# A change to a kernel

A Trainium2 kernel in Tile for eight cores. Each change is traced through the code before it is run; then its result is given, and at the end why.

## The inputs

From the reference program:

~~~python
D_MODEL = 1024
BATCH = 1
SEQ = 512
DEPTH = 4
N_MIXERS = 3
HEAD_DIM = 64
N_HEADS = D_MODEL // HEAD_DIM
Q_BLOCK = 128
NSA_KV_GROUPS = 4
NSA_CMP_LEN = 32
NSA_CMP_STRIDE = 16
NSA_CMP_HIDDEN = 256
NSA_SEL_LEN = 64
NSA_TOP_N = 16
NSA_WINDOW = 512
NSA_IN_DIM = N_HEADS * HEAD_DIM + 6 * NSA_KV_GROUPS * HEAD_DIM + 3 * N_HEADS
SB_IN_DIM = 3 * N_HEADS * HEAD_DIM
SWA_KV_HEADS = 2
SWA_WINDOW = 128
SWA_IN_DIM = (N_HEADS + 2 * SWA_KV_HEADS) * HEAD_DIM
D_FF = 2816
CONV_WIDTH = 3
RMS_EPS = 1e-6
NEG_INF = -1e30
SEL_FORCE = 1e4
N_NSA_LAYERS = (DEPTH + 2) // 3
N_SB_LAYERS = (DEPTH + 1) // 3
N_SWA_LAYERS = DEPTH // 3
kernel_name = "hybrid_nsa_stickbreak_swasink_convffn"
_drawn_inputs = setup_float32
def setup_float32(seed: int = 0) -> dict:
    key = jax.random.key(0)
    ks = jax.random.split(key, 20)
    f32 = jnp.float32
    hd = N_HEADS * HEAD_DIM
    def nrm(k, shape, fan_in):
        return jax.random.normal(k, shape, f32) * fan_in ** -0.5
    return {
        'x': jax.random.normal(ks[0], (BATCH, SEQ, D_MODEL), f32),
        'norm_g': 1.0 + 0.1 * jax.random.normal(ks[1], (DEPTH, 4, D_MODEL), f32),
        'nsa_w_in': nrm(ks[2], (N_NSA_LAYERS, D_MODEL, NSA_IN_DIM), D_MODEL),
        'nsa_cmp_pos': 0.1 * jax.random.normal(ks[3], (N_NSA_LAYERS, 2, NSA_CMP_LEN, HEAD_DIM), f32),
        'nsa_cmp_w1': nrm(ks[4], (N_NSA_LAYERS, 2, NSA_CMP_LEN * HEAD_DIM, NSA_CMP_HIDDEN), NSA_CMP_LEN * HEAD_DIM),
        'nsa_cmp_w2': nrm(ks[5], (N_NSA_LAYERS, 2, NSA_CMP_HIDDEN, HEAD_DIM), NSA_CMP_HIDDEN),
        'nsa_w_out': nrm(ks[6], (N_NSA_LAYERS, hd, D_MODEL), hd),
        'sb_w_in': nrm(ks[7], (N_SB_LAYERS, D_MODEL, SB_IN_DIM), D_MODEL),
        'sb_w_out': nrm(ks[8], (N_SB_LAYERS, hd, D_MODEL), hd),
        'swa_w_in': nrm(ks[9], (N_SWA_LAYERS, D_MODEL, SWA_IN_DIM), D_MODEL),
        'swa_sinks': 0.5 * jax.random.normal(ks[10], (N_SWA_LAYERS, N_HEADS), f32),
        'swa_w_out': nrm(ks[11], (N_SWA_LAYERS, hd, D_MODEL), hd),
        'ffn_w_up': nrm(ks[12], (DEPTH, D_MODEL, 2 * D_FF), D_MODEL),
        'ffn_conv_w': nrm(ks[13], (DEPTH, CONV_WIDTH, 2 * D_FF), CONV_WIDTH),
        'ffn_conv_b': 0.02 * jax.random.normal(ks[14], (DEPTH, 2 * D_FF), f32),
        'ffn_w_down': nrm(ks[15], (DEPTH, D_FF, D_MODEL), D_FF),
    }
def setup_float32(seed=0):
    import zlib
    import numpy as np
    out = dict(_drawn_inputs(seed))
    spreads = {}
    factors = {}
    for name, (base, spread) in spreads.items():
        noise = np.random.default_rng([zlib.crc32(name.encode()), seed]).standard_normal(out[name].shape)
        drawn = base * np.exp(spread * noise) if base else spread * noise
        out[name] = jnp.asarray(drawn.astype(out[name].dtype))
    for name, factor in factors.items():
        out[name] = (out[name] * factor).astype(out[name].dtype)
    return out
def setup_inputs():
    return {k: jnp.asarray(v).astype(jnp.bfloat16) for k, v in setup_float32(0).items()}
~~~

## The kernel

This version passes the check below.

~~~python
import ml_dtypes
import numpy as np
import concourse.bass as bass
from concourse import mybir
BF = mybir.dt.bfloat16
F32 = mybir.dt.float32
ACTF = mybir.ActivationFunctionType
OP = mybir.AluOpType
AX = mybir.AxisListType
RG = [list(range(8))]
NEG = -1.0e30
D, S, H, DH, FF = 1024, 512, 16, 64, 2816
FC = FF // 8
EPS = 1e-6
JP = [128, 128, 96]
def input_shard_spec():
    return {"x": (None, ("core_a", "core_b", "hbm"), None)}
def _host_tables():
    p = np.arange(128)
    x = np.arange(512)
    ident = np.eye(128, dtype=np.float32)
    pair = (p[:, None] % 64 == p[None, :] % 64).astype(np.float32)
    mdiag = np.where(p[None, :] >= p[:, None], 0.0, NEG)
    mstrict = np.where(p[None, :] > p[:, None], 0.0, NEG)
    mlow = np.where(p[None, :] < p[:, None], 0.0, NEG)
    ntri = np.where(p[:, None] >= p[None, :], -1.0, 0.0)
    n = np.arange(32)
    cmpm = np.where(x[None, :] >= 16 * n[:, None] + 31, 0.0, NEG)
    cmpm[31] = NEG
    cmpm = np.concatenate([cmpm, np.zeros((96, 512))], 0)
    bfc = np.concatenate([ident, mdiag, mstrict, mlow, ntri, cmpm], 1).astype(np.float32)
    f32c = pair.astype(np.float32)
    slopes = 2.0 ** (-8.0 * np.arange(1, 17) / 16)
    core = np.zeros((8, 128, 1600), np.float32)
    for c in range(8):
        for hh in range(2):
            s = slopes[2 * c + hh]
            b = np.where(x[None, :] - 384 <= p[:, None], s * (x[None, :] - 384.0), NEG)
            core[c, :, hh * 512:(hh + 1) * 512] = b
            y = np.arange(256)
            dist = 128 + p[:, None] - y[None, :]
            w = np.where((dist >= 0) & (dist < 128), s * (y[None, :] - 128.0), NEG)
            core[c, :, 1024 + hh * 256:1024 + (hh + 1) * 256] = w
            o = 1536 + hh * 16
            for j in range(4):
                core[c, :, o + j] = s * (128 * j + p)
                core[c, :, o + 4 + j] = -s * 128 * j
            core[c, :32, o + 8] = s * (16 * n + 31)
    t = np.arange(512).reshape(4, 128).T
    cb = np.zeros((8, 128, 2, 4, 32), np.float32)
    for c in range(8):
        for hh in range(2):
            s = slopes[2 * c + hh]
            cb[c, :, hh] = np.where(t[:, :, None] >= (16 * n + 31)[None, None, :], s * (16 * n + 31.0)[None, None, :], NEG)
    cb[..., 31] = NEG
    return bfc, f32c, core, cb.reshape(8, 128, 256)
def kernel(tc, ins, outs):
    nc = tc.nc
    out = outs[0]
    V, A, P, T, SP = nc.vector, nc.scalar, nc.gpsimd, nc.tensor, nc.sync
    from contextlib import ExitStack
    es = ExitStack()
    with es:
        const = es.enter_context(tc.sbuf_pool(name="const", bufs=1))
        wp = es.enter_context(tc.sbuf_pool(name="wp", bufs=1))
        st = es.enter_context(tc.sbuf_pool(name="st", bufs=1))
        land = es.enter_context(tc.sbuf_pool(name="land", bufs=1))
        psum = es.enter_context(tc.psum_pool(name="psum", bufs=8))
        def ps(shape=None, dt=F32):
            return psum.tile(shape or [128, 512], dt, name="ps", tag="ps")
        A.preload_act_table_set("natural_log_exp_and_others")
        pid = SP.partition_id()
        bfc_h, f32c_h, core_h, cb_h = _host_tables()
        t_bfc = nc.inline_tensor(bfc_h.astype(ml_dtypes.bfloat16), name="t_bfc")
        t_pair = nc.inline_tensor(f32c_h, name="t_pair")
        t_core = nc.inline_tensor(core_h, name="t_core")
        t_cb = nc.inline_tensor(cb_h, name="t_cb")
        xb = const.tile([128, 512], BF, name="xb")
        for hf in range(2):
            SP.dma_start(out=xb[hf * 64:(hf + 1) * 64, :], in_=ins["x"][0, :, hf * 512:(hf + 1) * 512])
        pair = const.tile([128, 128], F32, name="pair")
        SP.dma_start(out=pair[:], in_=t_pair[:, :])
        def load_g(l):
            g = wp.tile([128, 4, 512], BF, name="g", tag="g", bufs=2)
            for hf in range(2):
                src = ins["norm_g"][l, :, hf * 512:(hf + 1) * 512]
                SP.dma_start(out=g[hf * 64:(hf + 1) * 64, :, :], in_=src.unsqueeze(0).broadcast_to([64, 4, 512]))
            return g
        gts = {0: load_g(0)}
        bfc = const.tile([128, 1152], BF, name="bfc")
        SP.dma_start(out=bfc[:], in_=t_bfc[:, :])
        ident = bfc[:, 0:128]
        mdiag = bfc[:, 128:256]
        mstrict = bfc[:, 256:384]
        mlow = bfc[:, 384:512]
        ntri = bfc[:, 512:640]
        cmpm = bfc[:, 640:1152]
        nones = const.tile([128, 128], BF, name="nones")
        V.memset(nones[:], -1.0)
        def wslice(w, c0, n, nm, j=None):
            a = w[j, :, c0] if j is not None else w[:, c0]
            return a.rearrange("(k p) c -> p k c", p=128)
        def load_nsa_in(j):
            w = wp.tile([128, 8, 646], BF, name="w_in", tag="w_in", bufs=1)
            W = ins["nsa_w_in"]
            kv = [1024 + t * 256 + (pid // 2) * 64 for t in range(6)]
            def ld(dst0, src0, n):
                SP.dma_start(out=w[:, :, dst0:dst0 + n],
                             in_=W[j, :, bass.ds(src0, n)].rearrange("(k p) c -> p k c", p=128))
            ld(0, pid * 128, 128)
            ld(128, pid * 128 + 64, 64)
            ld(192, pid * 128, 64)
            ld(256, kv[2], 64)
            ld(320, kv[4], 64)
            ld(384, kv[0], 64)
            ld(448, kv[1], 64)
            ld(512, kv[3], 64)
            ld(576, kv[5], 64)
            ld(640, 2560 + pid * 6, 6)
            return w
        def load_nsa_cmp(j):
            w1 = wp.tile([128, 32, 256], BF, name="w1", tag="w1", bufs=1)
            for c in range(2):
                SP.dma_start(out=w1[c * 64:(c + 1) * 64, :, :],
                             in_=ins["nsa_cmp_w1"][j, c].rearrange("(l d) h -> d l h", d=64))
            w2 = wp.tile([128, 2, 2, 64], BF, name="w2", tag="w2", bufs=1)
            for c in range(2):
                SP.dma_start(out=w2[:, c, :, :], in_=ins["nsa_cmp_w2"][j, c].rearrange("(m p) d -> p m d", p=128))
            pos = wp.tile([32, 128], BF, name="pos", tag="pos", bufs=1)
            for c in range(2):
                SP.dma_start(out=pos[:, c * 64:(c + 1) * 64], in_=ins["nsa_cmp_pos"][j, c])
            return w1, w2, pos
        def load_sb_in():
            w = wp.tile([128, 8, 384], BF, name="w_in", tag="w_in", bufs=1)
            for t in range(3):
                SP.dma_start(out=w[:, :, t * 128:(t + 1) * 128],
                             in_=ins["sb_w_in"][0, :, bass.ds(t * 1024 + pid * 128, 128)].rearrange("(k p) c -> p k c", p=128))
            return w
        def load_swa_in():
            w = wp.tile([128, 8, 320], BF, name="w_in", tag="w_in", bufs=1)
            W = ins["swa_w_in"]
            kg = (pid // 4) * 64
            for d0, s0, n in [(0, pid * 128, 128), (128, 1024 + kg, 64), (192, 1024 + kg, 64), (256, 1152 + kg, 64)]:
                SP.dma_start(out=w[:, :, d0:d0 + n], in_=W[0, :, bass.ds(s0, n)].rearrange("(k p) c -> p k c", p=128))
            return w
        def load_wo(W, j):
            w = wp.tile([128, 8, 1024], BF, name="wo", tag="wo", bufs=1)
            SP.dma_start(out=w[:], in_=W[j].rearrange("(k p) c -> p k c", p=128))
            return w
        def load_up(l):
            w = wp.tile([128, 8, 2, FC], BF, name="wup", tag="wup", bufs=1)
            for gv in range(2):
                SP.dma_start(out=w[:, :, gv, :],
                             in_=ins["ffn_w_up"][l, :, bass.ds(gv * FF + pid * FC, FC)].rearrange("(k p) c -> p k c", p=128))
            return w
        def load_down(l):
            ws = []
            W = ins["ffn_w_down"][l].rearrange("(r q) c -> q r c", q=FC)
            for j in range(3):
                w = wp.tile([128, 8, 1024], BF, name="wd", tag="wd", bufs=3)
                n = JP[j]
                SP.dma_start(out=w[0:n, :, :], in_=W[j * 128:j * 128 + n])
                ws.append(w)
            return ws
        w_in0 = load_nsa_in(0)
        cmp0 = load_nsa_cmp(0)
        core = const.tile([128, 1600], F32, name="core")
        SP.dma_start(out=core[:], in_=t_core[bass.ds(pid, 1)].rearrange("o p f -> (o p) f"))
        cbt = const.tile([128, 2, 4, 32], F32, name="cbt")
        SP.dma_start(out=cbt[:].rearrange("p a b c -> p (a b c)"), in_=t_cb[bass.ds(pid, 1)].rearrange("o p f -> (o p) f"))
        bm = [core[:, hh * 512:(hh + 1) * 512] for hh in range(2)]
        bsw = [core[:, 1024 + hh * 256:1024 + (hh + 1) * 256] for hh in range(2)]
        col = [core[:, 1536 + hh * 16:1536 + (hh + 1) * 16] for hh in range(2)]
        wo0 = load_wo(ins["nsa_w_out"], 0)
        cp = const.tile([16, 2, FC], BF, name="cp")
        for gv in range(2):
            SP.dma_start(out=cp[0:12, gv, :], in_=ins["ffn_conv_w"][:, :, bass.ds(gv * FF + pid * FC, FC)].rearrange("l k c -> (l k) c"))
            SP.dma_start(out=cp[12:16, gv, :], in_=ins["ffn_conv_b"][:, bass.ds(gv * FF + pid * FC, FC)])
        snk = const.tile([128, 2], BF, name="snk")
        SP.dma_start(out=snk[:], in_=ins["swa_sinks"][0:1, bass.ds(pid * 2, 2)].broadcast_to([128, 2]))
        sink = const.tile([128, 2], F32, name="sink")
        V.tensor_copy(sink[:], snk[:])
        cpt = const.tile([128, 2, 3, 16], F32, name="cpt")
        for gv in range(2):
            for j in range(3):
                n = JP[j]
                pt = ps([128, 16], BF)
                T.transpose(pt[0:n, :], cp[:, gv, j * 128:j * 128 + n], ident[0:16, 0:16])
                V.tensor_copy(cpt[0:n, gv, j, :], pt[0:n, :])
        ag = [[land.tile([128, 8, 8, 64], BF, name=f"ag{k}")] for k in range(2)]
        aa = [land.tile([128, 8, 64], BF, name=f"aa{k}") for k in range(2)]
        fa = [[land.tile([128, 8, 64], BF, name=f"fa{k}_{j}") for j in range(3)] for k in range(2)]
        fin = ag[0][0][:].rearrange("p r k f -> p r (k f)")
        shared = [b[0][:] for b in ag] + [b[:] for b in aa] + [t[:] for b in fa for t in b]
        cc = es.enter_context(tc.collective(replica_groups=RG, shared_outs=shared, sems=40))
        semi = [0]
        def exchange(dst, src, **kw):
            s = cc.sems[semi[0]]
            semi[0] += 1
            inc = cc.remote_dma_broadcast_einops(dst, src, remote_sem=s, **kw)
            cc.wait_inc(s, inc, acquire=[dst])
        h = st.tile([128, 512], F32, name="h", tag="h", bufs=2)
        V.tensor_copy(h[:], xb[:])
        def small(shape, nm, dt=F32):
            return st.tile(shape, dt, name=nm, tag=nm, bufs=2)
        def sumsq(src):
            junk = st.tile([128, 512], BF, name="sqj", tag="sqj", bufs=1)
            ss = small([128, 1], "ss")
            A.activation(junk[:], src, ACTF.Square, accum_out=ss[:])
            return ss
        eps_t = const.tile([128, 1], F32, name="eps_t")
        V.memset(eps_t[:], EPS)
        nag = [0]
        def prenorm_gather(h, g_ap):
            ss = sumsq(h[:])
            hg = st.tile([128, 512], BF, name="hg", tag="hg", bufs=2)
            V.tensor_tensor(hg[:], h[:], g_ap, OP.mult)
            pr = ps([128, 64])
            T.matmul(pr[:], lhsT=ss[:].to_broadcast([128, 128]), rhs=pair[:, 0:64], start=True, stop=True)
            ln = small([128, 64], "ln64")
            A.activation(ln[:], pr[:], ACTF.Ln, bias=eps_t[:], scale=1.0 / D)
            rs = small([128, 64], "rs64")
            A.activation(rs[:], ln[:], ACTF.Exp, scale=-0.5)
            pt = ps([128, 4, 2, 64], BF)
            for c in range(4):
                T.transpose(pt[:, c, :, :].rearrange("p a b -> p (a b)"), hg[:, c * 128:(c + 1) * 128], ident)
            hs = st.tile([128, 8, 64], BF, name="hs", tag="hs", bufs=2)
            for hf in range(2):
                V.tensor_tensor(hs[:, hf * 4:(hf + 1) * 4, :], pt[:, :, hf, :],
                                rs[:].unsqueeze(1).broadcast_to([128, 4, 64]), OP.mult)
            buf = ag[nag[0] % 2][0]
            nag[0] += 1
            exchange(buf[:], hs[:], repeat="R p k f -> S p R k f")
            return buf
        def postnorm(u, h, g_ap):
            ss = sumsq(u[:])
            ug = st.tile([128, 512], F32, name="ug", tag="ug", bufs=1)
            V.tensor_tensor(ug[:], u[:], g_ap, OP.mult)
            pr = ps([128, 1])
            T.matmul(pr[:], lhsT=pair[:], rhs=ss[:], start=True, stop=True)
            ln = small([128, 1], "ln1")
            A.activation(ln[:], pr[:], ACTF.Ln, bias=eps_t[:], scale=1.0 / D)
            rs = small([128, 1], "rs1")
            A.activation(rs[:], ln[:], ACTF.Exp, scale=-0.5)
            hn = st.tile([128, 512], F32, name="h", tag="h", bufs=2)
            V.scalar_tensor_tensor(hn[:], ug[:], rs[:], h[:], OP.mult, OP.add)
            return hn
        def proj_cm(hb, w, c0, n, toks=True):
            o = ps()
            for k in range(8):
                T.matmul(o[0:n, :], lhsT=w[:, k, c0:c0 + n], rhs=hb[:, :, k, :], start=(k == 0), stop=(k == 7))
            return o
        def proj_tm(hb, w, c0, n, i):
            o = ps()
            for k in range(8):
                for r in range(2):
                    T.matmul(o[r * 64:(r + 1) * 64, 0:n], lhsT=hb[:, 2 * i + r, k, :], rhs=w[:, k, c0:c0 + n],
                             start=(k == 0), stop=(k == 7))
            return o
        def act_tile(nm, shape, dt=BF, bufs=1):
            return st.tile(shape, dt, name=nm, tag=nm, bufs=bufs)
        def max_cols(Sps, bias, m):
            junk = st.tile([128, 512], BF, name="mxj", tag="mxj", bufs=2)
            n = Sps.shape[-1]
            V.tensor_tensor_reduce(junk[:, 0:n], Sps, bias, 1.0, -1.0e29, OP.add, OP.max, m)
        def out_proj(oT, wo, cnt):
            dst = aa[cnt % 2]
            exchange(dst[:], oT[:], rearrange="R p (S f) -> S p R f", sizes={"f": 64})
            u = ps()
            for r in range(8):
                for hf in range(2):
                    T.matmul(u[hf * 64:(hf + 1) * 64, :], lhsT=dst[:, r, :], rhs=wo[:, r, hf * 512:(hf + 1) * 512],
                             start=(r == 0), stop=(r == 7))
            return u
        def softmax_T(q, kT, vaug, j_keys, negm, sb, tag, mask, O, nb):
            pass
        def nsa(hb, w, cmpw, wo, cnt):
            w1, w2, pos = cmpw
            qT = act_tile("qT", [128, 512])
            qsT = act_tile("qsT", [128, 512])
            kT = act_tile("kT", [128, 512])
            cT = act_tile("cT", [128, 512])
            pc = proj_cm(hb, w, 384, 128)
            V.tensor_copy(cT[:], pc[:])
            pq = proj_cm(hb, w, 0, 128)
            A.mul(qT[:], pq[:], 0.125)
            pk = proj_cm(hb, w, 256, 128)
            A.copy(kT[:], pk[:])
            pqs = proj_cm(hb, w, 128, 128)
            A.mul(qsT[:], pqs[:], 0.125)
            vS = act_tile("vS", [128, 4, 65])
            vW = act_tile("vW", [128, 4, 65])
            V.memset(vS[:, :, 64:65], 1.0)
            V.memset(vW[:, :, 64:65], 1.0)
            gt = act_tile("gt", [128, 4, 6], F32)
            for i in range(4):
                pv = proj_tm(hb, w, 512, 134, i)
                V.tensor_copy(vS[:, i, 0:64], pv[:, 0:64])
                V.tensor_copy(vW[:, i, 0:64], pv[:, 64:128])
                A.activation(gt[:, i, :], pv[:, 128:134], ACTF.Exp, scale=-1.0)
            V.tensor_scalar(gt[:], gt[:], 1.0, None, OP.add)
            V.reciprocal(gt[:], gt[:])
            posT = act_tile("posT", [128, 32], BF)
            pp = ps([128, 32], BF)
            T.transpose(pp[:], pos[:], ident[0:32, 0:32])
            V.tensor_copy(posT[:], pp[:])
            flat = act_tile("flat", [128, 32, 31])
            for lo in range(2):
                win = cT[:, 0:496].rearrange("p (n l) -> p l n", l=16) if lo == 0 else cT[:, 16:512].rearrange("p (n l) -> p l n", l=16)
                V.tensor_tensor(flat[:, lo * 16:(lo + 1) * 16, :], win,
                                posT[:, lo * 16:(lo + 1) * 16].unsqueeze(2).broadcast_to([128, 16, 31]), OP.add)
            hid_ps = [ps([128, 2, 32]) for _ in range(2)]
            for m in range(2):
                for l in range(32):
                    for c in range(2):
                        T.matmul(hid_ps[c][:, m, 0:31], lhsT=w1[c * 64:(c + 1) * 64, l, m * 128:(m + 1) * 128],
                                 rhs=flat[c * 64:(c + 1) * 64, l, :], start=(l == 0), stop=(l == 31))
            hid = act_tile("hid", [128, 2, 2, 32])
            he = act_tile("he", [128, 2, 2, 32], F32)
            for c in range(2):
                A.activation(he[:, c, :, 0:31], hid_ps[c][:, :, 0:31], ACTF.Exp, scale=-1.0)
                V.tensor_scalar(he[:, c, :, 0:31], he[:, c, :, 0:31], 1.0, None, OP.add)
                V.reciprocal(he[:, c, :, 0:31], he[:, c, :, 0:31])
                V.tensor_tensor(hid[:, c, :, 0:31], hid_ps[c][:, :, 0:31], he[:, c, :, 0:31], OP.mult)
            pck = ps([64, 32])
            pcv = ps([32, 64])
            for m in range(2):
                T.matmul(pck[:, 0:31], lhsT=w2[:, 0, m, :], rhs=hid[:, 0, m, 0:31], start=(m == 0), stop=(m == 1))
            for m in range(2):
                T.matmul(pcv[0:31, :], lhsT=hid[:, 1, m, 0:31], rhs=w2[:, 1, m, :], start=(m == 0), stop=(m == 1))
            ckT = act_tile("ckT", [64, 32])
            V.tensor_copy(ckT[:, 0:31], pck[:, 0:31])
            cv = act_tile("cv", [32, 65])
            V.memset(cv[:, 64:65], 1.0)
            V.tensor_copy(cv[0:31, 0:64], pcv[0:31, :])
            qsrc = {(0, 1): qT[0:64], (1, 1): qsT[0:64], (0, 2): qsT[64:128], (1, 2): qT[64:128],
                    (0, 0): qT[0:64], (1, 0): qsT[0:64]}
            ksrc = {1: kT[0:64], 2: kT[64:128]}
            PT = {}
            for hh in range(2):
                for b in (1, 2):
                    q, k = qsrc[hh, b], ksrc[b]
                    m = small([128, 4], "m4")
                    for i in range(4):
                        sp_ = ps()
                        n = (i + 1) * 128
                        T.matmul(sp_[:, 0:n], lhsT=q[:, i * 128:(i + 1) * 128], rhs=k[:, 0:n], start=True, stop=True)
                        max_cols(sp_[:, 0:n], bm[hh][:, 512 - n:512], m[:, i:i + 1])
                    nm = small([128, 4], "nm4", BF)
                    V.scalar_tensor_tensor(nm[:], m[:], -1.0, col[hh][:, 4:8], OP.mult, OP.add)
                    pts = []
                    for j in range(4):
                        tp = ps()
                        n = 512 - 128 * j
                        T.matmul(tp[:, 0:n], lhsT=k[:, j * 128:(j + 1) * 128], rhs=q[:, j * 128:512], start=True, stop=False)
                        T.matmul(tp[:, 0:128], lhsT=ident, rhs=mdiag, start=False, stop=False)
                        for i in range(j, 4):
                            T.matmul(tp[:, (i - j) * 128:(i - j + 1) * 128], lhsT=nm[:, i:i + 1].to_broadcast([128, 128]),
                                     rhs=ident, start=False, stop=(i == 3))
                        pt = st.tile([128, n], BF, name=f"pt{j}", tag=f"pt{j}", bufs=4)
                        A.activation(pt[:], tp[:, 0:n], ACTF.Exp, bias=col[hh][:, j:j + 1])
                        pts.append(pt)
                    PT[hh, b] = pts
            for hh in range(2):
                q = qsrc[hh, 0]
                m = small([128, 4], "m4")
                sp_ = ps([128, 4, 32])
                for i in range(4):
                    T.matmul(sp_[:, i, 0:31], lhsT=q[:, i * 128:(i + 1) * 128], rhs=ckT[:, 0:31], start=True, stop=True)
                for i in range(4):
                    max_cols(sp_[:, i, 0:31], cbt[:, hh, i, 0:31], m[:, i:i + 1])
                nm = small([128, 4], "nm4", BF)
                V.tensor_scalar(nm[:], m[:], -1.0, None, OP.mult)
                tp = ps()
                T.matmul(tp[0:31, :], lhsT=ckT[:, 0:31], rhs=q, start=True, stop=False)
                T.matmul(tp[0:31, :], lhsT=ident[0:31, 0:31], rhs=cmpm[0:31, :], start=False, stop=False)
                for i in range(4):
                    T.matmul(tp[0:31, i * 128:(i + 1) * 128], lhsT=nm[:, i:i + 1].to_broadcast([128, 31]), rhs=ident,
                             start=False, stop=(i == 3))
                pt = st.tile([32, 512], BF, name="ptc", tag="ptc", bufs=2)
                A.activation(pt[0:31, :], tp[0:31, :], ACTF.Exp, bias=col[hh][0:31, 8:9])
                PT[hh, 0] = pt
            oT = act_tile("oT", [128, 512])
            po = ps()
            for i in range(4):
                O = ps([128, 6, 65])
                for hh in range(2):
                    T.matmul(O[:, hh * 3, :], lhsT=PT[hh, 0][0:31, i * 128:(i + 1) * 128], rhs=cv[0:31, :], start=True, stop=True)
                    for b, v in ((1, vS), (2, vW)):
                        for j in range(i + 1):
                            T.matmul(O[:, hh * 3 + b, :], lhsT=PT[hh, b][j][:, (i - j) * 128:(i - j + 1) * 128],
                                     rhs=v[:, j, :], start=(j == 0), stop=(j == i))
                cf = small([128, 6], "cf")
                V.tensor_scalar(cf[:], O[:, :, 64], 1e-30, None, OP.max)
                V.reciprocal(cf[:], cf[:])
                V.tensor_tensor(cf[:], cf[:], gt[:, i, :], OP.mult)
                on = st.tile([128, 3, 2, 64], BF, name="on", tag="on", bufs=2)
                V.tensor_tensor(on[:].rearrange("p b h d -> p h b d"), O[:, :, 0:64].rearrange("p (h b) d -> p h b d", h=2),
                                cf[:].rearrange("p (h b) -> p h b", h=2).unsqueeze(3).broadcast_to([128, 2, 3, 64]), OP.mult)
                for b in range(3):
                    T.matmul(po[:, i * 128:(i + 1) * 128], lhsT=on[:, b, :, :].rearrange("p h d -> p (h d)"), rhs=ident,
                             start=(b == 0), stop=(b == 2))
            V.tensor_copy(oT[:], po[:])
            return out_proj(oT, wo, cnt)
        def sb(hb, w, wo, cnt):
            qT = act_tile("qT", [128, 512])
            kT = act_tile("kT", [128, 512])
            pq = proj_cm(hb, w, 0, 128)
            A.mul(qT[:], pq[:], 0.125)
            pk = proj_cm(hb, w, 128, 128)
            V.tensor_copy(kT[:], pk[:])
            v = act_tile("v", [128, 4, 128])
            for i in range(4):
                pv = proj_tm(hb, w, 256, 128, i)
                V.tensor_copy(v[:, i, :], pv[:, 0:128])
            zs, sps = {}, {}
            for hh in range(2):
                q, k = qT[hh * 64:(hh + 1) * 64], kT[hh * 64:(hh + 1) * 64]
                big = [ps(), ps(), ps()]
                zt = [big[0][:, :], big[1][:, 0:384], big[2][:, 0:256], big[1][:, 384:512]]
                for j in range(4):
                    n = 512 - 128 * j
                    T.matmul(zt[j], lhsT=k[:, j * 128:(j + 1) * 128], rhs=q[:, j * 128:512], start=(j < 3), stop=True, skip_group_check=True)
                    T.matmul(zt[j][:, 0:128], lhsT=ident, rhs=mstrict, start=False, stop=True, skip_group_check=True)
                zs[hh] = zt
            for hh in range(2):
                for j in range(4):
                    n = 512 - 128 * j
                    s_ = st.tile([128, n], BF, name=f"pt{j}", tag=f"pt{j}", bufs=4)
                    A.activation(s_[:], zs[hh][j], ACTF.Softplus)
                    sps[hh, j] = s_
            aT = {}
            for hh in range(2):
                for j in (3, 2, 1, 0):
                    n = 512 - 128 * j
                    zt = zs[hh][j]
                    for jj in range(3, j, -1):
                        T.matmul(zt[:, (jj - j) * 128:], lhsT=nones[:], rhs=sps[hh, jj][:], start=False, stop=True, skip_group_check=True)
                    T.matmul(zt, lhsT=ntri, rhs=sps[hh, j][:], start=False, stop=True, skip_group_check=True)
            for hh in range(2):
                for j in (3, 2, 1, 0):
                    n = 512 - 128 * j
                    a_ = st.tile([128, n], BF, name=f"at{j}", tag=f"at{j}", bufs=2)
                    A.activation(a_[:], zs[hh][j], ACTF.Exp)
                    aT[hh, j] = a_
            po = ps()
            for hh in range(2):
                for j in range(4):
                    T.matmul(po[hh * 64:(hh + 1) * 64, j * 128:512], lhsT=v[:, j, hh * 64:(hh + 1) * 64], rhs=aT[hh, j][:],
                             start=(j == 0), stop=(j == 3))
            oT = act_tile("oT", [128, 512])
            V.tensor_copy(oT[:], po[:])
            return out_proj(oT, wo, cnt)
        def swa(hb, w, wo, cnt):
            qT = act_tile("qT", [128, 512])
            kT = act_tile("kT", [128, 512])
            pq = proj_cm(hb, w, 0, 128)
            A.mul(qT[:], pq[:], 0.125)
            pk = proj_cm(hb, w, 128, 128)
            V.tensor_copy(kT[:], pk[:])
            v = act_tile("vS", [128, 4, 65])
            V.memset(v[:, :, 64:65], 1.0)
            for i in range(4):
                pv = proj_tm(hb, w, 256, 64, i)
                V.tensor_copy(v[:, i, 0:64], pv[:, 0:64])
            PT, sk = {}, {}
            for hh in range(2):
                q, k = qT[hh * 64:(hh + 1) * 64], kT[hh * 64:(hh + 1) * 64]
                m = small([128, 4], "m4")
                for i in range(4):
                    sp_ = ps()
                    x0 = 128 if i == 0 else 0
                    T.matmul(sp_[:, x0:256], lhsT=q[:, i * 128:(i + 1) * 128], rhs=k[:, (i - 1) * 128 + x0:(i + 1) * 128], start=True, stop=True)
                    max_cols(sp_[:, x0:256], bsw[hh][:, x0:256], m[:, i:i + 1])
                skt = small([128, 4], "skt")
                V.tensor_scalar(skt[:], col[hh][:, 0:4], sink[:, hh:hh + 1], None, OP.add)
                ma = small([128, 4], "ma4")
                V.tensor_tensor(ma[:], m[:], col[hh][:, 4:8], OP.subtract)
                V.tensor_tensor(ma[:], ma[:], skt[:], OP.max)
                nm = small([128, 4], "nm4", BF)
                V.tensor_scalar(nm[:], ma[:], -1.0, None, OP.mult)
                V.tensor_tensor(skt[:], skt[:], nm[:], OP.add)
                es_ = small([128, 4], "esk")
                A.activation(es_[:], skt[:], ACTF.Exp)
                sk[hh] = es_
                pts = []
                for j in range(4):
                    tp = ps()
                    n = 256 if j < 3 else 128
                    T.matmul(tp[:, 0:n], lhsT=k[:, j * 128:(j + 1) * 128], rhs=q[:, j * 128:j * 128 + n], start=True, stop=False)
                    T.matmul(tp[:, 0:128], lhsT=ident, rhs=mdiag, start=False, stop=False)
                    if j < 3:
                        T.matmul(tp[:, 128:256], lhsT=ident, rhs=mlow, start=False, stop=False)
                    for i in range(j, min(j + 2, 4)):
                        T.matmul(tp[:, (i - j) * 128:(i - j + 1) * 128], lhsT=nm[:, i:i + 1].to_broadcast([128, 128]),
                                 rhs=ident, start=False, stop=(i == min(j + 1, 3)))
                    pt = st.tile([128, 256], BF, name=f"pw{j}", tag=f"at{j}", bufs=2)
                    A.activation(pt[:, 0:n], tp[:, 0:n], ACTF.Exp, bias=col[hh][:, j:j + 1])
                    pts.append(pt)
                PT[hh] = pts
            oT = act_tile("oT", [128, 512])
            po = ps()
            for i in range(4):
                O = ps([128, 2, 65])
                for hh in range(2):
                    js = [i - 1, i] if i else [0]
                    for j in js:
                        T.matmul(O[:, hh, :], lhsT=PT[hh][j][:, (i - j) * 128:(i - j + 1) * 128], rhs=v[:, j, :],
                                 start=(j == js[0]), stop=(j == i))
                cf = small([128, 2], "cf2")
                for hh in range(2):
                    V.tensor_tensor(cf[:, hh:hh + 1], O[:, hh, 64:65], sk[hh][:, i:i + 1], OP.add)
                V.reciprocal(cf[:], cf[:])
                on = st.tile([128, 2, 64], BF, name="on2", tag="on2", bufs=2)
                V.tensor_tensor(on[:], O[:, :, 0:64], cf[:].unsqueeze(2).broadcast_to([128, 2, 64]), OP.mult)
                T.matmul(po[:, i * 128:(i + 1) * 128], lhsT=on[:].rearrange("p h d -> p (h d)"), rhs=ident, start=True, stop=True)
            V.tensor_copy(oT[:], po[:])
            return out_proj(oT, wo, cnt)
        def ffn(hb, l, wup, wd):
            dsts = fa[l % 2]
            for j in range(3):
                n = JP[j]
                ys = []
                for gv in (1, 0):
                    o = ps()
                    for k in range(8):
                        T.matmul(o[0:n, :], lhsT=wup[:, k, gv, j * 128:j * 128 + n], rhs=hb[:, :, k, :], start=(k == 0), stop=(k == 7))
                    y = st.tile([128, 512], F32, name="y", tag="y", bufs=4)
                    c = lambda t: cpt[0:n, gv, j, t:t + 1]
                    A.activation(y[0:n, :], o[0:n, :], ACTF.Identity, bias=c(12 + l), scale=c(3 * l + 2))
                    V.scalar_tensor_tensor(y[0:n, 1:], o[0:n, 0:511], c(3 * l + 1), y[0:n, 1:], OP.mult, OP.add)
                    V.scalar_tensor_tensor(y[0:n, 2:], o[0:n, 0:510], c(3 * l), y[0:n, 2:], OP.mult, OP.add)
                    ys.append(y)
                sg = st.tile([128, 512], F32, name="sg", tag="sg", bufs=2)
                A.activation(sg[0:n, :], ys[1][0:n, :], ACTF.Silu)
                gT = st.tile([128, 512], BF, name="gT", tag="gT", bufs=2)
                V.tensor_tensor(gT[0:n, :], sg[0:n, :], ys[0][0:n, :], OP.mult)
                exchange(dsts[j][0:n], gT[0:n, :], rearrange="R p (S f) -> S p R f", sizes={"f": 64})
            u = ps()
            for j in range(3):
                n = JP[j]
                for r in range(8):
                    for hf in range(2):
                        T.matmul(u[hf * 64:(hf + 1) * 64, :], lhsT=dsts[j][0:n, r, :], rhs=wd[j][0:n, r, hf * 512:(hf + 1) * 512],
                                 start=(j == 0 and r == 0), stop=(j == 2 and r == 7))
            return u
        w_cur = (w_in0, cmp0, wo0)
        for l in range(4):
            g = gts[l]
            hb = prenorm_gather(h, g[:, 0, :])
            wup = load_up(l)
            wd = load_down(l)
            w_in, cmpw, wo = w_cur
            if l in (0, 3):
                u = nsa(hb, w_in, cmpw, wo, l)
            elif l == 1:
                u = sb(hb, w_in, wo, l)
            else:
                u = swa(hb, w_in, wo, l)
            h = postnorm(u, h, g[:, 1, :])
            hb = prenorm_gather(h, g[:, 2, :])
            if l < 3:
                gts[l + 1] = load_g(l + 1)
                if l == 0:
                    w_cur = (load_sb_in(), None, load_wo(ins["sb_w_out"], 0))
                elif l == 1:
                    w_cur = (load_swa_in(), None, load_wo(ins["swa_w_out"], 0))
                else:
                    w_cur = (load_nsa_in(1), load_nsa_cmp(1), load_wo(ins["nsa_w_out"], 1))
            u = ffn(hb, l, wup, wd)
            h = postnorm(u, h, g[:, 3, :])
        hf16 = st.tile([128, 512], BF, name="hf16", tag="hg", bufs=2)
        V.tensor_copy(hf16[:], h[:])
        exchange(fin, hf16[:], repeat="R p f -> S p R f")
        for hf in range(2):
            SP.dma_start(out=out[0, :, hf * 512:(hf + 1) * 512].rearrange("(r p) f -> p r f", p=64),
                         in_=fin[hf * 64:(hf + 1) * 64, :, :])
~~~

## The check

Each version is built for the chip and then run in the instruction-level simulator with its race detector on. The run must end, and the outputs must be finite and agree with the reference within bounds. A version can fail by a data race, a semaphore race, a deadlock, NaN or inf, wrong values, a read of memory that it has not written, or a refusal by the build. The simulator fills memory that was never written with NaN and refuses most reads of bytes that still belong to an earlier tile. Tile gives a tile its slot at its first write; tiles of one tag take their slots in the order in which the code first writes them, while other ready work may be reordered; a deadlock over slots is found when the kernel is built.

## Change 1, to the kernel above

~~~diff
--- before.py
+++ after.py
@@ -101,22 +101,20 @@
             a = w[j, :, c0] if j is not None else w[:, c0]
             return a.rearrange("(k p) c -> p k c", p=128)
         def load_nsa_in(j):
-            w = wp.tile([128, 8, 646], BF, name="w_in", tag="w_in", bufs=1)
+            w = wp.tile([128, 8, 518], BF, name="w_in", tag="w_in", bufs=1)
             W = ins["nsa_w_in"]
             kv = [1024 + t * 256 + (pid // 2) * 64 for t in range(6)]
             def ld(dst0, src0, n):
                 SP.dma_start(out=w[:, :, dst0:dst0 + n],
                              in_=W[j, :, bass.ds(src0, n)].rearrange("(k p) c -> p k c", p=128))
+            ld(256, kv[0], 64)
+            ld(320, kv[1], 64)
             ld(0, pid * 128, 128)
-            ld(128, pid * 128 + 64, 64)
-            ld(192, pid * 128, 64)
-            ld(256, kv[2], 64)
-            ld(320, kv[4], 64)
-            ld(384, kv[0], 64)
-            ld(448, kv[1], 64)
-            ld(512, kv[3], 64)
-            ld(576, kv[5], 64)
-            ld(640, 2560 + pid * 6, 6)
+            ld(128, kv[2], 64)
+            ld(192, kv[4], 64)
+            ld(384, kv[3], 64)
+            ld(448, kv[5], 64)
+            ld(512, 2560 + pid * 6, 6)
             return w
         def load_nsa_cmp(j):
             w1 = wp.tile([128, 32, 256], BF, name="w1", tag="w1", bufs=1)
@@ -137,10 +135,10 @@
                              in_=ins["sb_w_in"][0, :, bass.ds(t * 1024 + pid * 128, 128)].rearrange("(k p) c -> p k c", p=128))
             return w
         def load_swa_in():
-            w = wp.tile([128, 8, 320], BF, name="w_in", tag="w_in", bufs=1)
+            w = wp.tile([128, 8, 256], BF, name="w_in", tag="w_in", bufs=1)
             W = ins["swa_w_in"]
             kg = (pid // 4) * 64
-            for d0, s0, n in [(0, pid * 128, 128), (128, 1024 + kg, 64), (192, 1024 + kg, 64), (256, 1152 + kg, 64)]:
+            for d0, s0, n in [(0, pid * 128, 128), (128, 1024 + kg, 64), (192, 1152 + kg, 64)]:
                 SP.dma_start(out=w[:, :, d0:d0 + n], in_=W[0, :, bass.ds(s0, n)].rearrange("(k p) c -> p k c", p=128))
             return w
         def load_wo(W, j):
@@ -153,17 +151,57 @@
                 SP.dma_start(out=w[:, :, gv, :],
                              in_=ins["ffn_w_up"][l, :, bass.ds(gv * FF + pid * FC, FC)].rearrange("(k p) c -> p k c", p=128))
             return w
-        def load_down(l):
-            ws = []
+        def load_down(l, j):
             W = ins["ffn_w_down"][l].rearrange("(r q) c -> q r c", q=FC)
-            for j in range(3):
-                w = wp.tile([128, 8, 1024], BF, name="wd", tag="wd", bufs=3)
-                n = JP[j]
-                SP.dma_start(out=w[0:n, :, :], in_=W[j * 128:j * 128 + n])
-                ws.append(w)
-            return ws
-        w_in0 = load_nsa_in(0)
-        cmp0 = load_nsa_cmp(0)
+            w = wp.tile([128, 8, 1024], BF, name=f"wd{j}", tag=f"wd{j}", bufs=1)
+            n = JP[j]
+            SP.dma_start(out=w[0:n, :, :], in_=W[j * 128:j * 128 + n])
+            return w
+        WT = {}
+        gates_n = [0]
+        def gate(src):
+            gates_n[0] += 1
+            t = const.tile([1, 2], BF, name=f"gate{gates_n[0]}")
+            SP.dma_start(out=t[0:1, 0:1], in_=src)
+        mix_in = [lambda: load_nsa_in(0), load_sb_in, load_swa_in, lambda: load_nsa_in(1)]
+        mix_out = [("nsa_w_out", 0), ("sb_w_out", 0), ("swa_w_out", 0), ("nsa_w_out", 1)]
+        def fetch(what, l):
+            if what == "in":
+                WT["in", l] = mix_in[l]()
+            elif what == "cmp":
+                WT["cmp", l] = load_nsa_cmp(0 if l == 0 else 1)
+            elif what == "wo":
+                WT["wo", l] = load_wo(ins[mix_out[l][0]], mix_out[l][1])
+            elif what == "up":
+                WT["up", l] = load_up(l)
+            elif what == "g":
+                gts[l] = load_g(l)
+            else:
+                WT[what, l] = load_down(l, what)
+        plan = {
+            ("M", 0): [("cmp", 0), ("wo", 0), ("up", 0), (0, 0)],
+            ("X", 0): [(1, 0)],
+            ("F", 0): [(2, 0), ("g", 1), ("in", 1)],
+            ("Y", 0): [("wo", 1)],
+            ("M", 1): [("up", 1), (0, 1)],
+            ("X", 1): [(1, 1)],
+            ("F", 1): [(2, 1), ("g", 2), ("in", 2)],
+            ("Y", 1): [("wo", 2)],
+            ("M", 2): [("up", 2), (0, 2)],
+            ("X", 2): [(1, 2)],
+            ("F", 2): [(2, 2), ("g", 3), ("in", 3)],
+            ("Y", 2): [("cmp", 3)],
+            ("M", 3): [("wo", 3), ("up", 3), (0, 3), (1, 3)],
+            ("X", 3): [(2, 3)],
+            ("F", 3): [],
+            ("Y", 3): [],
+        }
+        def run_plan(seg, l, src):
+            if plan[seg, l]:
+                gate(src)
+                for what, ll in plan[seg, l]:
+                    fetch(what, ll)
+        fetch("in", 0)
         core = const.tile([128, 1600], F32, name="core")
         SP.dma_start(out=core[:], in_=t_core[bass.ds(pid, 1)].rearrange("o p f -> (o p) f"))
         cbt = const.tile([128, 2, 4, 32], F32, name="cbt")
@@ -171,7 +209,6 @@
         bm = [core[:, hh * 512:(hh + 1) * 512] for hh in range(2)]
         bsw = [core[:, 1024 + hh * 256:1024 + (hh + 1) * 256] for hh in range(2)]
         col = [core[:, 1536 + hh * 16:1536 + (hh + 1) * 16] for hh in range(2)]
-        wo0 = load_wo(ins["nsa_w_out"], 0)
         cp = const.tile([16, 2, FC], BF, name="cp")
         for gv in range(2):
             SP.dma_start(out=cp[0:12, gv, :], in_=ins["ffn_conv_w"][:, :, bass.ds(gv * FF + pid * FC, FC)].rearrange("l k c -> (l k) c"))
@@ -187,11 +224,11 @@
                 pt = ps([128, 16], BF)
                 T.transpose(pt[0:n, :], cp[:, gv, j * 128:j * 128 + n], ident[0:16, 0:16])
                 V.tensor_copy(cpt[0:n, gv, j, :], pt[0:n, :])
-        ag = [[land.tile([128, 8, 8, 64], BF, name=f"ag{k}")] for k in range(2)]
+        ag = [land.tile([128, 8, 8, 64], BF, name=f"ag{k}") for k in range(2)]
         aa = [land.tile([128, 8, 64], BF, name=f"aa{k}") for k in range(2)]
         fa = [[land.tile([128, 8, 64], BF, name=f"fa{k}_{j}") for j in range(3)] for k in range(2)]
-        fin = ag[0][0][:].rearrange("p r k f -> p r (k f)")
-        shared = [b[0][:] for b in ag] + [b[:] for b in aa] + [t[:] for b in fa for t in b]
+        fin = ag[0][:].rearrange("p r k f -> p r (k f)")
+        shared = [b[:] for b in ag] + [b[:] for b in aa] + [t[:] for b in fa for t in b]
         cc = es.enter_context(tc.collective(replica_groups=RG, shared_outs=shared, sems=40))
         semi = [0]
         def exchange(dst, src, **kw):
@@ -228,7 +265,7 @@
             for hf in range(2):
                 V.tensor_tensor(hs[:, hf * 4:(hf + 1) * 4, :], pt[:, :, hf, :],
                                 rs[:].unsqueeze(1).broadcast_to([128, 4, 64]), OP.mult)
-            buf = ag[nag[0] % 2][0]
+            buf = ag[nag[0] % 2]
             nag[0] += 1
             exchange(buf[:], hs[:], repeat="R p k f -> S p R k f")
             return buf
@@ -250,6 +287,12 @@
             for k in range(8):
                 T.matmul(o[0:n, :], lhsT=w[:, k, c0:c0 + n], rhs=hb[:, :, k, :], start=(k == 0), stop=(k == 7))
             return o
+        def proj_pair(hb, w, c0, c1):
+            o = ps()
+            for k in range(8):
+                for t, c in ((0, c0), (1, c1)):
+                    T.matmul(o[t * 64:(t + 1) * 64, :], lhsT=w[:, k, c:c + 64], rhs=hb[:, :, k, :], start=(k == 0), stop=(k == 7))
+            return o
         def proj_tm(hb, w, c0, n, i):
             o = ps()
             for k in range(8):
@@ -266,6 +309,8 @@
         def out_proj(oT, wo, cnt):
             dst = aa[cnt % 2]
             exchange(dst[:], oT[:], rearrange="R p (S f) -> S p R f", sizes={"f": 64})
+            run_plan("X", cnt, dst[0:1, 0, 0:1])
+            wo = WT["wo", cnt]
             u = ps()
             for r in range(8):
                 for hf in range(2):
@@ -280,13 +325,13 @@
             qsT = act_tile("qsT", [128, 512])
             kT = act_tile("kT", [128, 512])
             cT = act_tile("cT", [128, 512])
-            pc = proj_cm(hb, w, 384, 128)
+            pc = proj_cm(hb, w, 256, 128)
             V.tensor_copy(cT[:], pc[:])
             pq = proj_cm(hb, w, 0, 128)
             A.mul(qT[:], pq[:], 0.125)
-            pk = proj_cm(hb, w, 256, 128)
+            pk = proj_cm(hb, w, 128, 128)
             A.copy(kT[:], pk[:])
-            pqs = proj_cm(hb, w, 128, 128)
+            pqs = proj_pair(hb, w, 64, 0)
             A.mul(qsT[:], pqs[:], 0.125)
             vS = act_tile("vS", [128, 4, 65])
             vW = act_tile("vW", [128, 4, 65])
@@ -294,7 +339,7 @@
             V.memset(vW[:, :, 64:65], 1.0)
             gt = act_tile("gt", [128, 4, 6], F32)
             for i in range(4):
-                pv = proj_tm(hb, w, 512, 134, i)
+                pv = proj_tm(hb, w, 384, 134, i)
                 V.tensor_copy(vS[:, i, 0:64], pv[:, 0:64])
                 V.tensor_copy(vW[:, i, 0:64], pv[:, 64:128])
                 A.activation(gt[:, i, :], pv[:, 128:134], ACTF.Exp, scale=-1.0)
@@ -429,6 +474,7 @@
                     s_ = st.tile([128, n], BF, name=f"pt{j}", tag=f"pt{j}", bufs=4)
                     A.activation(s_[:], zs[hh][j], ACTF.Softplus)
                     sps[hh, j] = s_
+            A.preload_act_table_set("natural_log_exp_and_others")
             aT = {}
             for hh in range(2):
                 for j in (3, 2, 1, 0):
@@ -456,12 +502,12 @@
             kT = act_tile("kT", [128, 512])
             pq = proj_cm(hb, w, 0, 128)
             A.mul(qT[:], pq[:], 0.125)
-            pk = proj_cm(hb, w, 128, 128)
+            pk = proj_pair(hb, w, 128, 128)
             V.tensor_copy(kT[:], pk[:])
             v = act_tile("vS", [128, 4, 65])
             V.memset(v[:, :, 64:65], 1.0)
             for i in range(4):
-                pv = proj_tm(hb, w, 256, 64, i)
+                pv = proj_tm(hb, w, 192, 64, i)
                 V.tensor_copy(v[:, i, 0:64], pv[:, 0:64])
             PT, sk = {}, {}
             for hh in range(2):
@@ -536,6 +582,9 @@
                 gT = st.tile([128, 512], BF, name="gT", tag="gT", bufs=2)
                 V.tensor_tensor(gT[0:n, :], sg[0:n, :], ys[0][0:n, :], OP.mult)
                 exchange(dsts[j][0:n], gT[0:n, :], rearrange="R p (S f) -> S p R f", sizes={"f": 64})
+            A.preload_act_table_set("natural_log_exp_and_others")
+            run_plan("Y", l, dsts[2][0:1, 0, 0:1])
+            wd = [WT[j, l] for j in range(3)]
             u = ps()
             for j in range(3):
                 n = JP[j]
@@ -544,30 +593,23 @@
                         T.matmul(u[hf * 64:(hf + 1) * 64, :], lhsT=dsts[j][0:n, r, :], rhs=wd[j][0:n, r, hf * 512:(hf + 1) * 512],
                                  start=(j == 0 and r == 0), stop=(j == 2 and r == 7))
             return u
-        w_cur = (w_in0, cmp0, wo0)
         for l in range(4):
             g = gts[l]
             hb = prenorm_gather(h, g[:, 0, :])
-            wup = load_up(l)
-            wd = load_down(l)
-            w_in, cmpw, wo = w_cur
+            if l == 1:
+                A.preload_act_table_set("softplus")
+            run_plan("M", l, hb[0:1, 0, 0, 0:1])
             if l in (0, 3):
-                u = nsa(hb, w_in, cmpw, wo, l)
+                u = nsa(hb, WT["in", l], WT["cmp", l], None, l)
             elif l == 1:
-                u = sb(hb, w_in, wo, l)
+                u = sb(hb, WT["in", l], None, l)
             else:
-                u = swa(hb, w_in, wo, l)
+                u = swa(hb, WT["in", l], None, l)
             h = postnorm(u, h, g[:, 1, :])
             hb = prenorm_gather(h, g[:, 2, :])
-            if l < 3:
-                gts[l + 1] = load_g(l + 1)
-                if l == 0:
-                    w_cur = (load_sb_in(), None, load_wo(ins["sb_w_out"], 0))
-                elif l == 1:
-                    w_cur = (load_swa_in(), None, load_wo(ins["swa_w_out"], 0))
-                else:
-                    w_cur = (load_nsa_in(1), load_nsa_cmp(1), load_wo(ins["nsa_w_out"], 1))
-            u = ffn(hb, l, wup, wd)
+            A.preload_act_table_set("silu_and_others")
+            run_plan("F", l, hb[0:1, 0, 0, 0:1])
+            u = ffn(hb, l, WT["up", l], None)
             h = postnorm(u, h, g[:, 3, :])
         hf16 = st.tile([128, 512], BF, name="hf16", tag="hg", bufs=2)
         V.tensor_copy(hf16[:], h[:])
~~~

### Trace

1. Hunks in order.
 - `load_nsa_in`: `w_in` goes from 646 to 518 columns; the swapped query copy is dropped and the K/V and gate columns move.
 - `load_swa_in`: 320 to 256 columns; the duplicate key copy is dropped.
 - `load_down(l, j)`: one tile per call, tags `wd0..wd2`, `bufs=1`, in place of tag `wd`, `bufs=3`.
 - New `WT`, `gate`, `fetch`, `plan`, `run_plan`; the early `cmp0` and `wo0` loads go.
 - `ag` loses one list level; `fin`, `shared` and `buf` follow.
 - New `proj_pair`: one `ps` tile, two halves.
 - `out_proj` gains `run_plan("X", ...)` and `wo = WT["wo", cnt]`.
 - `nsa` and `swa` column offsets change.
 - Preloads of activation sets are added in `sb`, `ffn` and the layer loop.
 - `ffn` gains `run_plan("Y", ...)` and takes `wd` from `WT`; the layer loop uses `WT`.

2. NSA columns. Loads now give 0:128 query, 128:192 `kv[2]`, 192:256 `kv[4]`, 256:320 `kv[0]`, 320:384 `kv[1]`, 384:448 `kv[3]`, 448:512 `kv[5]`, 512:518 gates. Reads: `proj_cm(hb, w, 256, 128)` gives kv0 then kv1, as 384 did. `proj_cm(hb, w, 128, 128)` gives kv2 then kv4, as 256 did. `proj_tm(hb, w, 384, 134, i)` ends at 518, so gates stand at output columns 128:134. Every column is written, and no read passes 518.

3. `proj_pair(hb, w, 64, 0)`. Half t=0 uses columns 64:128 (the second head), out partitions 0:64; t=1 uses columns 0:64, out 64:128. The old copy had `ld(128, pid*128+64, 64)` then `ld(192, pid*128, 64)`: the same order, so `qsT` is unchanged. Does the second `start` at k=0 clear the first half's bits? The Trainium skill's PSUM page puts the zero region at bank × quadrants written; halves 0:64 and 64:128 cover quadrants 0-1 and 2-3, which are disjoint. Accumulation is safe. Output starts 0 and 64 are legal column tiles, and 512 fp32 columns are one bank. Both are TensorE column tiles of one K=128 row span, so the row-tile collision does not arise.

4. SWA columns: 0:128 query, 128:192 key, 192:256 value. `proj_pair(hb, w, 128, 128)` puts the same key in both halves, as the doubled load did. `proj_tm(hb, w, 192, 64, i)` reads 192:256. Closed.

5. Names in `WT`, by layer.
 - l=0: `in` from `fetch("in", 0)`; M0 gives `cmp`, `wo`, `up`, wd 0; X0 wd 1; F0 wd 2.
 - l=1: `in` F0, `wo` Y0, `up` and wd 0 M1, wd 1 X1, wd 2 F1.
 - l=2: `in` F1, `wo` Y1, `up` and wd 0 M2, wd 1 X2, wd 2 F2.
 - l=3: `in` F2, `cmp` Y2, `wo`, `up`, wd 0, wd 1 M3, wd 2 X3.
 `g` 1, 2, 3 come in F0, F1, F2. The integer keys reach the `else` of `fetch` and call `load_down(l, what)`. Each read follows its load in program order: `wo` is looked up after `run_plan("X")`, `wd` after `run_plan("Y")`, `WT["up", l]` after F. No key is missing. Empty lists at F3 and Y3 skip the gate.

6. Does any single-slot tag get rewritten while its last reader lies later in program order?
 - `wo` for layer 1 in Y0: the last reader is layer 0's `out_proj`, earlier.
 - `wup` for layer 1 in M1: the last reader is ffn 0, earlier.
 - `wd0..2` for layer 1 in M1, X1, F1: readers are the final matmuls of ffn 0, earlier.
 - `w_in` in F0: readers are in nsa 0, earlier. `w1`, `w2`, `pos` in Y2: readers in nsa 0.
 - `g`, two slots: g2 in F1 takes g0's slot, whose last read is postnorm at the end of layer 0.
 - wd 2 of layer 3 in X3 takes ffn 2's slot, earlier.
 No load waits on an instruction traced after it, so slots close no cycle.

7. Can gates block SP in a cycle? `gate` reads `hb`, `aa` or `fa` after its exchange. For M0 the exchange needs `xb`, `pair`, `g` and `bfc`, all loaded earlier. For M1 it needs layer 0's result, whose wd 2 was loaded at F0 and `wo` at M0. Each gate depends only on earlier work, the same program runs on all cores, and nothing reads a gate tile. The order stays acyclic.

8. Gate operands. `hb[0:1, 0, 0, 0:1]` is [1, 1] bf16 of a [128,8,8,64] tile; `dst[0:1, 0, 0:1]` is [1, 1] of [128,8,64]; the output `t[0:1, 0:1]` is [1, 1]. Both are SBUF with equal dtype, so there is no cast on HWDGE. Partition 0 lies in every exchange's destination, `dsts[2][0:96]` included, and `acquire=[dst]` precedes the read. The unwritten second gate element is never read. There are 14 gates under distinct names.

9. Who orders a gate's read of a landing buffer before the next remote write there? Take M3: it reads `ag[0]`, and the last exchange writes `fin`, which is also `ag[0]`. The matmul readers are ordered through the data sent later, but no compute consumes the gate tile. If peers relied on data alone, a peer's write could meet a gate still in flight; the Trainium skill says queue order on a DMA engine is no completion order. Tile, however, records the gate as a reader of the tile, and its collectives carry ready signals that peers wait for. A ready signal for `ag[0]` that follows Tile's recorded readers waits for the gate DMA too. The lines of `remote_dma_broadcast_einops` are not printed, so this stays the main doubt; nothing printed shows an unordered write.

10. Semaphores for exchanges: 2 gathers + 1 + 3 per layer = 6, times 4 = 24, plus the final one = 25, within `sems=40`. Unchanged, since gates take none of `cc.sems`.

11. Activation sets. In layer 1, `softplus` is preloaded after the prenorm's Ln/Exp; `A.mul` and Softplus follow, then the natural-log set before the Exps. In ffn the Silu set precedes Identity and Silu, and the natural-log set follows. The Trainium skill's ScalarE page says the compiler back end places a load before every activation that needs one, so a preload in the wrong place costs time, not values. Whether `"softplus"` and `"silu_and_others"` are accepted names is not visible; a wrong name would be a refusal.

12. Space: `w_in` loses 128 columns × 8 × 2 = 2048 bytes per partition; the `wd` total is unchanged; 14 gates padded to 32 bytes add 448. The total falls. `ag` indices agree: `ag[nag[0] % 2]` and `b[:] for b in ag`.

13. Weighing. Layout, keys, slots and PSUM groups all close. The riskiest new access is the gate's DMA read of a landing buffer against the next remote write; Tile's record of the reader, together with the ready signals its peers wait for, is what closes it. Ranked after it is a refusal of an activation set name. The forecast is a pass, with a race as the second possibility.

Verdict before the run: it passes the check (chance of passing: 73 in 100).

### Result

The version failed with a data race.

~~~text
concourse.bass_interp.WorkerRaceCondition: Worker process crashed during simulation: 2 (exit code 1), 3 (exit code 1), 4 (exit code 1), 5 (exit code 1), 6 (exit code 1), 7 (exit code 1), 8 (exit code 1)
Worker 2 raised bass_rust.RaceCondition: Multi-core race on ag0_165: prior op issued by core 1, current op issued by core 0 (detected on core 1)
WRITE(ag0_165) without proper synchronization with prior op READ(ag0_165) that updates DMAHW4_88 to 64, but this WRITE only waited on DMAHW4_88 >= 48. The prior op is SDMA packets on HWDGE queue of SP (qSPDynamicHW) engines 0 (#28 on engine 0).
Prior Instruction I-204 :  SP DMACopy wait:S[DMAHW4_88]>=48 out=[dt.bfloat16@gate1_203_set:[[2, 1], [1, 1]]] in=[dt.bfloat16@ag0_165_set:[[4096, 1], [1, 1]]] queue=qSPDynamicHW mode=Copy oob_is_err=True cce_op=AluOpType.bypass single_packet=False ant_dge_precooked=False  update:S[DMAHW4_88]+=16 layer=timed_kernel
Current Instruction I-1106 :  PL RemoteDMABroadcastHostgenTriggerAnt wait:S[DVE_88]>=115 out=[dt.bfloat16@ag0_165_set:[[4096, 128], [1, 4096]]] in=[dt.bfloat16@hs_1103_set:[[512, 128], [1, 512]]] contiguous_bytes=1024 remote_sem=107 remote_sem_name=collective_6_88 local_sem_update=SyncUpdate(sync_type='semaphore', id=155, ant_name='DMAHOSTGEN3_88', update_mode='sem-add-imm', update_value=16, update_reg=None) src_stride_d=0 src_stride_i=262144 src_stride_j=0 dst_stride_s=1024 dst_stride_i=262144 dst_stride_j=0 dim_i=128 dim_j=1 dst_shared=False cce=0 cce_dtype=0 replica_group_size=8 port_peer_o [cut]
Prior Instruction Traceback:
File "kernel.py", line 601, in kernel
run_plan("M", l, hb[0:1, 0, 0, 0:1])
File "kernel.py", line 201, in run_plan
gate(src)
File "kernel.py", line 165, in gate
SP.dma_start(out=t[0:1, 0:1], in_=src)
~~~

## Trying a fix

Step 9 raised this danger and dismissed it. Prior I-204 is the M0 gate reading `ag0` into `gate1`; it raises DMAHW4_88 to 64. Current I-1106, likely layer 1's first gather, broadcasts `hs` from core 0 into core 1's `ag0`, ordered only behind DMAHW4_88 >= 48; its printed line is cut. Peers learn that `ag0` is free through data core 1 sends after its matmuls, but nothing sent depends on `gate1`. The added `SP.dma_start(out=t[0:1, 0:1], in_=src)` is the fault. A repair must put the landing buffer's read on an engine whose queue order precedes later sends. A VectorE copy into a private tile does this, and the DMA gates on that tile. Mending `gate` covers every M, X, F and Y gate.

~~~diff
--- before.py
+++ after.py
@@ -163,5 +163,7 @@
             gates_n[0] += 1
             t = const.tile([1, 2], BF, name=f"gate{gates_n[0]}")
-            SP.dma_start(out=t[0:1, 0:1], in_=src)
+            s = const.tile([1, 2], BF, name=f"gsrc{gates_n[0]}")
+            V.tensor_copy(s[0:1, 0:1], src)
+            SP.dma_start(out=t[0:1, 0:1], in_=s[0:1, 0:1])
         mix_in = [lambda: load_nsa_in(0), load_sb_in, load_swa_in, lambda: load_nsa_in(1)]
         mix_out = [("nsa_w_out", 0), ("sb_w_out", 0), ("swa_w_out", 0), ("nsa_w_out", 1)]
~~~

The DMA reads only a private tile that is never rewritten. VectorE reads the landing buffer ahead of its own work on `oT`, `gT` or `hs`, so each later send is ordered behind that read. Fourteen more tiles cost about 448 bytes, less than `w_in` released. Remaining risks are the scheduler placing a copy unusually late on VectorE, and a second race or a wrong value hidden until now; both look small. Chance of passing: 86 in 100.

The patched version passed the check.

The pass confirms that `gate`'s read of a landing buffer was the fault; the patched version was not run on a chip. The patch cures it and keeps the prefetch plan. It gives up some freedom on VectorE, whose in-order queue now holds 14 copies that wait for exchanges. The read need not move to an engine's queue, as the text before the patch has it: a send that waits for the gate's DMA, and on which the next writer depends, would also order it. Another place to mend is the `run_plan` calls, whose source could be a local tile computed from the exchanged data, such as `kT`.

## Why change 1 failed

A peer's push must be ordered after every earlier read, on the receiver, of the bytes that it overwrites, and `cc.wait_inc` orders this core's own later accesses of the buffers in `acquire=`, not a peer's later push behind this core's reads. Before the change `hb` was read only by matmuls, whose results feed the later sends.

On a chip nothing is harmed and only the checker objects: a late read could change only the contents of `gate1`, which nothing uses.

The trace in hindsight. Step 9 reached the right kind of pair, a gate's read of `ag[0]` against a peer's later push, and dismissed it with "Tile, however, records the gate as a reader of the tile, and its collectives carry ready signals that peers wait for". No ready signal is printed in `exchange`: it calls the broadcast and `cc.wait_inc(s, inc, acquire=[dst])`. Tile's record of a local reader was taken as binding on a remote core.

Step 9's own remark, that matmul readers are ordered by the data sent later while nothing consumes the gate tile, was the finding. Applied to the first gate, M0, it meets the third gather, since `nag[0]` is then 2 and selects `ag[0]` again. Step 9 chose M3 and `fin` instead, a later case. Step 13 repeats the false closure. Recounts of 14 gates, 25 exchanges and 2048 bytes saved hold.

To carry over. When a change adds a local read of a buffer that peers push into, trace from that read's completion to a send that the next writer depends on; a read whose result nobody consumes has no such path through data, so queue order, or another wait or signal that covers the read, must be found in the code.
